# A change to a kernel

A Trainium2 kernel in Tile. Each change is traced through the code before it is run; then its result is given, and at the end why.

## The inputs

From the reference program:

~~~python
D_MODEL = 1024
BATCH = 1
SEQ = 256
DEPTH = 1
CONV_DIM = 1024
CONV_WIDTH = 3
DIFF_HEADS = 8
DIFF_HEAD_DIM = 64
DIFF_V_DIM = 2 * DIFF_HEAD_DIM
Q_BLOCK = 128
N_BUCKETS = 32
MAX_DISTANCE = 128
MEM_LEN = 256
CROSS_HEADS = 4
CROSS_HEAD_DIM = D_MODEL // CROSS_HEADS
PEER_HEADS = 8
N_KEYS = 128
N_EXPERTS = N_KEYS * N_KEYS
PEER_TOPK = 16
PEER_DK = 256
PEER_DK_HALF = PEER_DK // 2
PEER_CHUNK = 128
IN_SPLITS = [CONV_DIM, CONV_DIM, CONV_DIM,
             DIFF_HEADS * 2 * DIFF_HEAD_DIM,
             DIFF_HEADS * 2 * DIFF_HEAD_DIM,
             DIFF_HEADS * DIFF_V_DIM,
             D_MODEL, D_MODEL]
IN_COLS = sum(IN_SPLITS)
DEPTH_2 = 2
N_A = DEPTH_2 // 2
N_B = DEPTH_2 - N_A
HEAD_DIM = 64
MIX_WIDTH = D_MODEL
MEM_HEADS = 4
MEM_WIDTH = MEM_HEADS * HEAD_DIM
MAIN_WIDTH = MIX_WIDTH - MEM_WIDTH
POOL_WINDOWS = (2, 4, 8, 16)
POOL_GROUPS = len(POOL_WINDOWS)
POOL_GROUP_DIM = MAIN_WIDTH // POOL_GROUPS
SWA_Q_HEADS = MAIN_WIDTH // HEAD_DIM
WINDOW = 128
def setup_inputs(seed=0):
    out = dict(first_inputs(seed))
    for name, value in second_inputs(seed + 1).items():
        if name != "x":
            out[name + "_2"] = value
    return out
def setup_inputs(seed=0):
    import zlib
    import numpy as np
    out = dict(_drawn_inputs(seed))
    spreads = {}
    factors = {'lambda_q1': 5.273,
     'lambda_k2': 8.0,
     'subln_g': 6.29,
     'norm_cross_g': 8.0,
     'norm_mem_g': 8.0,
     'norm_ffn_g': 8.0,
     'w_pq': 3.941,
     'sub_keys': 3.964,
     'peer_u': 4.354,
     'peer_v': 3.938,
     'norm_mix_2': 4.254,
     'pool_scale_2': 4.228,
     'kv_norm_2': 8.0,
     'k_norm_2': 8.0,
     'q_norm_2': 23.104,
     'mem_norm_2': 8.0,
     'mem_q_norm_2': 8.0,
     'mem_k_norm_2': 8.0,
     'sinks_2': 64.0,
     'norm_mlp_2': 5.459}
    for name, (base, spread) in spreads.items():
        noise = np.random.default_rng([zlib.crc32(name.encode()), seed]).standard_normal(out[name].shape)
        drawn = base * np.exp(spread * noise) if base else spread * noise
        out[name] = __import__('jax').numpy.asarray(drawn.astype(out[name].dtype))
    for name, factor in factors.items():
        out[name] = (out[name] * factor).astype(out[name].dtype)
    return out
~~~

## The kernel

This version passes the check below. Parts that the changes do not touch are left out, as marked.

~~~python
import math
from contextlib import ExitStack
import concourse.bass as bass
import concourse.tile as tile
from concourse import mybir
from concourse._compat import with_exitstack
F32 = mybir.dt.float32
F32R = mybir.dt.float32r
F16 = mybir.dt.float16
I32 = mybir.dt.int32
U32 = mybir.dt.uint32
AF = mybir.ActivationFunctionType
OP = mybir.AluOpType
AX = mybir.AxisListType
P = 128
T = 256
KC = 8
NEG = -1e30
OUT = (6, 7, 0, 1, 2, 3, 4, 5)
QSLOT = (0, 3, 1, 4, 2, 5, 6, 9, 7, 10, 8, 11)
EARLY, LATE = ((0, 1, 2, 3, 4, 5), (6, 7)), ((0, 1, 4, 5), (2, 3), (6, 7))
PARTS = ((0, 32), (32, 56), (56, 92), (92, 128))
N_FIRST = 64
GSCALE = 2.0 ** 15
_FIELDS = (
    ("g_mix", 8), ("one", 1), ("ident", 128), ("iota", 128), ("blk", 2),
    ("g_cross", 8), ("g_mem", 8), ("g_ffn", 8), ("g_final", 8),
    ("conv", 24), ("subln", 1), ("lamv", 256), ("pool_scale", 6), ("g_kv", 8),
    ("g_mix2", 16), ("g_memn2", 16), ("g_mlp2", 16), ("kn", 1), ("qn", 1), ("mqn", 2), ("mkn", 2),
    ("sinks", 12),
)
OFF = {}
_o = 0
for _n, _w in _FIELDS:
    OFF[_n] = (_o, _o + _w)
    _o += _w
N_SMALL, N_FAST = _o, 8
def plan(main, units, new_first=False):
    n = max([len(main)] + [a + len(b) for a, b in units])
    rank = lambda f: f.rank
    out = []
    for i in range(n):
        now = sorted(((i - a, b) for a, b in units if 0 <= i - a < len(b)), key=lambda t: t[0])
        mid = sorted((f for k, b in (now if new_first else now[::-1]) for f in b[k][0]), key=rank)
        if i < len(main):
            main[i].mid += mid
            out.append(main[i])
        else:
            out += mid
        out += sorted((f for k, b in now for f in b[k][1]), key=rank)
    return out
def within(main, items, first=0, last=None):
    last = len(main) if last is None else last
    k, n = 0, last - first
    for i in range(n):
        want = (len(items) * (i + 1)) // n
        main[first + i].mid += items[k:want]
        k = want
    return main
@with_exitstack
def tile_two_blocks(ctx: ExitStack, tc: tile.TileContext, d: dict, outT: bass.AP):
    nc = tc.nc
    ctx.enter_context(tc.manual_schedule())
    sb = ctx.enter_context(tc.tile_pool(name="sb", bufs=1))
    pp = ctx.enter_context(tc.tile_pool(name="pp", bufs=1, space=bass.MemoryType.PSUM))
    V, S, TE = nc.vector, nc.scalar, nc.tensor
    hook = d.get("hook")
    if hook: V, S, TE = hook.wrap(V, 'DVE'), hook.wrap(S, 'Activation'), hook.wrap(TE, 'PE')
    WB, LB, RB = 3, 2, 4
    late = []
    def lin_ps(shape):
        return pp.tile(shape, F32, name="lin_ps", tag="lin", bufs=2)
    def acc_ps():
        return pp.tile([P, 2, 512], F32, name="acc_ps", tag="acc", bufs=2)
    def misc_ps(shape):
        return pp.tile(shape, F32, name="misc_ps", tag="misc", bufs=2)
    def tmp(n, tag="tmp", bufs=3, dt=F32):
        return sb.tile([P, n], dt, name=tag, tag=tag, bufs=bufs)
    def mul(out, a, b):
        V.tensor_tensor(out, a, b, op=OP.mult)
    def add(out, a, b):
        V.tensor_tensor(out, a, b, op=OP.add)
    def sub(out, a, b):
        V.tensor_tensor(out, a, b, op=OP.subtract)
    def stt(out, a, s, b, op0, op1):
        V.scalar_tensor_tensor(out, a, s, b, op0=op0, op1=op1)
    def acopy(out, a, scale=1.0):
        S.activation(out, a, AF.Copy, scale=scale)
    small = sb.tile([P, N_SMALL], F32, name="small")
    x = sb.tile([P, KC, T], F32, name="x")
    nc.scalar.dma_start(small[:, :N_FAST], d["small"][:, :N_FAST])
    nc.scalar.dma_start(small[:, N_FAST:], d["small"][:, N_FAST:])
    def C(name, i=0, n=None):
        a, b = OFF[name]
        return small[:, a + i:(b if n is None else a + i + n)]
    ident = C("ident")
    one = C("one")
    hA = [sb.tile([P, KC, T], F32R, name=f"hA{i}") for i in range(2)]
    acc = sb.tile([P, T], F32, name="acc")
    rbc = sb.tile([P, T], F32, name="rbc")
    def part(i, dt=F32):
        a, b = PARTS[i]
        return sb.tile([P, (b - a) * T], dt, name=f"part{i}", tag=f"part{i}", bufs=1)
    class Arena:
        def __init__(self, t):
            self.t, self.o = t, 0
        def take(self, *shape):
            n = math.prod(shape)
            v = self.t[:, self.o:self.o + n]
            self.o += n
            if len(shape) == 1:
                return v
            names = " ".join(f"a{i}" for i in range(len(shape)))
            return v.rearrange(f"p ({names}) -> p {names}", **{f"a{i}": s for i, s in enumerate(shape)})
    class Step:
        def __init__(self, run, src=None):
            self.mid, self.hold, self.rank = [], 0, 0
            self.run, self.src, self.label = run, src, getattr(run, 'label', run.__qualname__.split('.<locals>.')[-2])
    def flush():
        while late:
            late.pop(0)()
    def middle(step):
        for s in step.mid:
            s.run()
        flush()
        if hook: hook.label = step.label
    def execute(steps, loads, opening):
        lin = [s for s in steps if s.src is not None]
        state = {"load": 0, "hi": 0, "lo": 0}
        def upto(what, f, n):
            while state[what] < min(len(lin), n):
                f(lin[state[what]])
                state[what] += 1
        def load(s):
            s.raw = sb.tile([P, 1024], F32, name="raw", tag="raw", bufs=RB)
            nc.sync.dma_start(s.raw, s.src)
        def high(s):
            s.hi = sb.tile([P, 1024], F32R, name="whi", tag="whi", bufs=WB)
            acopy(s.hi, s.raw)
        def low(s):
            s.lo = sb.tile([P, 1024], F32R, name="wlo", tag="wlo", bufs=LB)
            sub(s.lo, s.raw, s.hi)
        done = 0
        for n in range(RB):
            loads[n]()
            upto("load", load, n + 1)
        for n in range(WB):
            opening[n]()
            upto("hi", high, n + 1)
            flush()
            upto("lo", low, min(n + 1, LB))
        upto("load", load, LB + RB)
        for s in steps:
            if hook: hook.label = s.label
            if s.src is None:
                s.run()
                flush()
                continue
            def ahead(n):
                upto("hi", high, n + WB)
                upto("lo", low, n + LB)
                upto("load", load, n + LB + RB)
            done += 1
            s.ahead = lambda n=0: ahead(done + n)
            s.run(s.hi, s.lo)
            if not s.hold:
                s.ahead()
            flush()
    def fm(w, c, act, evac, order=EARLY):
        passes = []
        for n in range(len(order) + 1):
            passes += [(k, a, 0) for a in range(2) for ks in order[n:n + 1] for k in ks]
            passes += [(k, 0, 1) for ks in order[max(n - 1, 0):n] for k in ks]
        def run(hi, lo):
            ws = [v.rearrange("p (k n) -> p k n", k=KC) for v in (hi, lo)]
            ps = lin_ps([P, T])
            for n, (k, a, b) in enumerate(passes):
                TE.matmul(ps, ws[a][:, k], act[b][:, k], start=n == 0, stop=n == 3 * KC - 1)
            middle(step)
            evac(c, ps)
        run.label = 'fm:' + evac.__qualname__.split('.<locals>.')[-1 if 'lambda' not in evac.__qualname__ else -2] + str(c)
        step = Step(run, w[c])
        return step
    def tm(w, u, act, evac):
        st = {}
        def half(h):
            def run(hi, lo):
                wh = hi.rearrange("p (k n) -> p k n", k=4)
                wl = lo.rearrange("p (k n) -> p k n", k=4)
                if h == 0:
                    st["ps"] = lin_ps([P, 2, T])
                ps = st["ps"]
                for k in range(4):
                    for tt in range(2):
                        a0 = act[0][:, 4 * h + k, tt * P:(tt + 1) * P]
                        TE.matmul(ps[:, tt], a0, wh[:, k], start=h == 0 and k == 0 and tt == 0, stop=False,
                                  skip_group_check=True)
                        TE.matmul(ps[:, tt], a0, wl[:, k], start=False, stop=False, skip_group_check=True)
                for k in range(4):
                    for tt in range(2):
                        a1 = act[1][:, 4 * h + k, tt * P:(tt + 1) * P]
                        TE.matmul(ps[:, tt], a1, wh[:, k], start=False, stop=h == 1 and k == 3, skip_group_check=True)
                middle(out[h])
                if h == 1:
                    evac(u, ps)
            return run
        out = [Step(half(h), w[u, h]) for h in range(2)]
        return out
    def split(hi, lo, src):
        acopy(hi, src)
        late.append(lambda: sub(lo, src, hi))
    def gain_split(dst, c, src, g):
        acopy(dst[0][:, c], src, scale=g)
        late.append(lambda: stt(dst[1][:, c], src, g, dst[0][:, c], OP.mult, OP.subtract))
    def rsqrt(ms):
        n = ms.shape[1]
        y, t = tmp(n, "rs_y", 4), tmp(n, "rs_t", 2)
        V.tensor_scalar(y.bitcast(I32), ms.bitcast(I32), -0.5, 1597463007.0, op0=OP.mult, op1=OP.add)
        for _ in range(3):
            stt(t, y, -0.5, y, OP.mult, OP.mult)
            mul(t, t, ms)
            stt(y, t, 1.5, y, OP.add, OP.mult)
        return y
    def spread_tokens(out, col):
        for tt in range(2):
            TE.transpose(out[:, tt * P:(tt + 1) * P], col(tt), ident)
    def token_sums(key, sq, chunks=1):
        ps = AT["sum", key] = misc_ps([P, 2])
        for tt in range(2):
            for c in range(chunks):
                a = sq[:, c, tt * P:(tt + 1) * P] if chunks > 1 else sq[:, tt * P:(tt + 1) * P]
                TE.matmul(ps[:, tt:tt + 1], a, one, start=c == 0, stop=c == chunks - 1)
    def add_square(c, src):
        t = acc if c == 0 else tmp(T, "t1k", 4)
        S.activation(t, src, AF.Square)
        if c:
            late.append(lambda: add(acc, acc, t))
    def fold(sq, n):
        add(sq[:, :n], sq[:, :n], sq[:, n:2 * n])
    def token_scale(key, eps=1e-6):
        ms = tmp(2, "ms", 2)
        V.tensor_scalar(ms, AT.pop(("sum", key)), 1.0 / 1024, eps, op0=OP.mult, op1=OP.add)
        y = rsqrt(ms)
        R[key] = sb.tile([P, 2], F32, name="r_" + key)
        V.tensor_copy(R[key], y)
    def token_row(key, bc):
        ps = misc_ps([P, T])
        spread_tokens(ps, lambda tt: R[key][:, tt:tt + 1].to_broadcast([P, P]))
        acopy(bc, ps)
    def scaled(r, s, name):
        q = sb.tile([P, 2], F32, name=name)
        V.tensor_scalar(q, r, s, None, op0=OP.mult)
        return q
    steps = []
    R, AT = {}, {}
    def do(f, *a):
        def run():
            if hook: hook.label = f.__name__ + str([q for q in a if isinstance(q, (int, str))])
            f(*a)
        run.label = f.__name__
        return Step(run)
    def ranked(rank, f):
        f.rank = rank
        return f
    def scale_unit(key, sq, bc=None, also=(), chunks=1):
        last = [do(token_scale, key)] + list(also)
        return ([([], [do(token_sums, key, sq, chunks)]), (last, [])]
                + ([([], [do(token_row, key, bc)])] if bc is not None else []))
    def dump(name, f):
        if "dbg_" + name in d:
            steps.append(do(lambda: nc.sync.dma_start(d["dbg_" + name], f())))
    a0 = Arena(part(0, F32R))
    r1 = [a0.take(KC, T) for _ in range(2)]
    r2 = [a0.take(KC, T) for _ in range(2)]
    a1 = Arena(part(1))
    kF = a1.take(KC, T)
    bias = a1.take(8, T)
    o_at = a1.take(KC, T)
    a2 = Arena(part(2))
    qF = a2.take(KC, T)
    vT = a2.take(2, 1024)
    thc = a2.take(KC, T)
    tha = a2.take(KC, T)
    upad = [a2.take(2 + T) for _ in range(2)]
    r2bc = a2.take(T)
    a3 = Arena(part(3))
    memx = a3.take(KC, T)
    ckF = a3.take(KC, T)
    m1 = ckF
    sq_m = ckF.rearrange("p c t -> p (c t)")
    cvT = a3.take(2, 1024)
    e_bufs = [a3.take(2, T) for _ in range(2)]
    s_bufs = [a3.take(2, T) for _ in range(2)]
    aT_bufs = [a3.take(2, T) for _ in range(2)]
    sq_a = a3.t[:, a3.o - 2048:a3.o].rearrange("p (c t) -> p c t", c=KC)
    def load_x(c):
        nc.sync.dma_start(x[:, c:c + 2], d["xT"][:, c:c + 2])
    def start_norm(n):
        if n < 2:
            for c in range(4 * n, 4 * n + 4):
                gain_split(hA, c, x[:, c], C("g_mix", c, 1))
        else:
            for c in (0, 4):
                S.activation(sq_a[:, c:c + 4], x[:, c:c + 4], AF.Square)
    def start_scales():
        mul(r2bc, rbc, rbc)
        R["r8"] = scaled(R["mix"], 0.125, "r8")
        V.memset(upad[0][:, 0:2], 0.0)
        V.memset(upad[1][:, 0:2], 0.0)
        t = tmp(128)
        lv = C("lamv").rearrange("p (a b n) -> p a b n", a=2, b=2)
        mul(t.rearrange("p (a n) -> p a n", a=2), lv[:, :, 0], lv[:, :, 1])
        l2 = tmp(2, "lam2", 1)
        V.tensor_reduce(l2, t.rearrange("p (a n) -> p a n", a=2), axis=AX.X, op=OP.add)
        S.activation(l2, l2, AF.Exp)
        nl = sb.tile([P, 1], F32, name="nlam")
        sub(nl, l2[:, 1:2], l2[:, 0:1])
        V.tensor_scalar(nl, nl, -(0.8 - 0.6 * math.exp(0.0)), None, op0=OP.add)
        R["nlam"] = nl
        sg = sb.tile([P, 1], F32, name="subg")
        V.tensor_scalar(sg, C("subln"), 1.0 - (0.8 - 0.6 * math.exp(0.0)), None, op0=OP.mult)
        R["subg"] = sg
    def mem_chunk(c):
        gain_split(r2, c, memx[:, c], C("g_mem", c, 1))
    def mem_square(n):
        S.activation(sq_m[:, 1024 * n:1024 * (n + 1)], memx[:, 4 * n:4 * n + 4], AF.Square)
    def ev_v(dst, rname):
        def f(u, ps):
            for tt in range(2):
                acopy(dst[:, tt, u * T:(u + 1) * T], ps[:, tt], scale=R[rname][:, tt:tt + 1])
        return f
    def ev_copy(dst):
        return lambda c, ps: acopy(dst[:, c], ps)
    def ev_k(dst, bc):
        return lambda c, ps: mul(dst[:, c], ps, bc())
    def ev_cc(c, ps):
        R["tcc"] = tmp(T, "t1k", 4)
        mul(R["tcc"], ps, r2bc)
    def ev_cx(c, ps):
        u = upad[c % 2]
        mul(u[:, 2:], ps, R["tcc"])
        cv = tmp(T, "t1k", 4)
        acopy(cv, u[:, 2:], scale=C("conv", 16 + c, 1))
        stt(cv, u[:, 1:1 + T], C("conv", 8 + c, 1), cv, OP.mult, OP.add)
        stt(cv, u[:, 0:T], C("conv", c, 1), cv, OP.mult, OP.add)
        R["cv"] = cv
    def ev_cb(c, ps):
        y = tmp(T)
        mul(y, ps, R["cv"])
        split(r1[0][:, c], r1[1][:, c], y)
    def ev_gc(c, ps):
        t = tmp(T)
        mul(t, ps, rbc)
        S.activation(t, t, AF.Tanh, scale=0.5)
        stt(thc[:, c], t, 1.0, rbc, OP.add, OP.mult)
    def ev_ga(c, ps):
        t = tmp(T)
        mul(t, ps, rbc)
        S.activation(tha[:, c], t, AF.Tanh, scale=0.5)
    def at_logits(h):
        ps = AT["l"] = acc_ps()
        for qb, o in ((1, 0), (0, T)):
            nk = P * (qb + 1)
            for c in range(2):
                TE.matmul(ps[:, c, o:o + nk], qF[c * 64:(c + 1) * 64, h, qb * P:(qb + 1) * P],
                          kF[c * 64:(c + 1) * 64, h, :nk], start=True, stop=True)
    def at_exps(h):
        nb, sm = tmp(4, "nb", 4), tmp(4, "sm", 4)
        for qb, o in ((1, 0), (0, T)):
            nk, s = P * (qb + 1), s_bufs[qb]
            stt(s[:, :, :nk], AT["l"][:, :, o:o + nk], R["r8"][:, qb:qb + 1],
                bias[:, h:h + 1, T - nk:].to_broadcast([P, 2, nk]), OP.mult, OP.add)
            V.tensor_reduce(nb[:, 2 * qb:2 * qb + 2], s[:, :, :nk], axis=AX.X, op=OP.max, negate=True)
            for c in range(2):
                n = 2 * qb + c
                S.activation(e_bufs[qb][:, c, :nk], s[:, c, :nk], AF.Exp, bias=nb[:, n:n + 1],
                             accum_out=sm[:, n:n + 1])
        AT["sm"] = sm
    def at_probs(h):
        sm = AT["sm"]
        V.reciprocal(sm, sm)
        s2_ = sm.rearrange("p (b c) -> p b c", b=2)[:, :, 1]
        mul(s2_, s2_, R["nlam"].to_broadcast([P, 2]))
        for qb in (1, 0):
            nk, s, e = P * (qb + 1), s_bufs[qb], e_bufs[qb]
            V.tensor_scalar(e[:, 1, :nk], e[:, 1, :nk], sm[:, 2 * qb + 1:2 * qb + 2], None, op0=OP.mult)
            stt(s[:, 0, :nk], e[:, 0, :nk], sm[:, 2 * qb:2 * qb + 1], e[:, 1, :nk], OP.mult, OP.add)
    def at_transpose(h):
        ps = misc_ps([P, 2, T])
        for qb in range(2):
            for kb in range(qb + 1):
                TE.transpose(ps[:, kb, qb * P:(qb + 1) * P], s_bufs[qb][:, 0, kb * P:(kb + 1) * P], ident)
        aT = aT_bufs[h % 2]
        acopy(aT[:, 0], ps[:, 0])
        acopy(aT[:, 1, P:], ps[:, 1, P:])
    ms_at = sb.tile([P, 16], F32, name="ms_at")
    def at_out(h):
        aT = aT_bufs[h % 2]
        ps = AT["o"] = misc_ps([P, T])
        TE.matmul(ps, vT[:, 0, h * P:(h + 1) * P], aT[:, 0], start=True, stop=False, skip_group_check=True)
        TE.matmul(ps[:, P:], vT[:, 1, h * P:(h + 1) * P], aT[:, 1, P:], start=False, stop=True,
                  skip_group_check=True)
    def at_square(h):
        V.tensor_copy(o_at[:, h], AT["o"])
        AT["sq"] = tmp(T, "t1k", 4)
        S.activation(AT["sq"], AT["o"], AF.Square)
    def at_sums(h):
        ps = AT["ss"] = misc_ps([P, 2])
        for tt in range(2):
            TE.matmul(ps[:, tt:tt + 1], AT["sq"][:, tt * P:(tt + 1) * P], one, start=True, stop=True)
    def at_mean(h):
        V.tensor_scalar(ms_at[:, 2 * h:2 * h + 2], AT["ss"], 1.0 / 128, 1e-5, op0=OP.mult, op1=OP.add)
    def at_scale():
        AT["r"] = rsqrt(ms_at)
    def at_row(h):
        ps = AT["row"] = misc_ps([P, T])
        spread_tokens(ps, lambda tt: AT["r"][:, 2 * h + tt:2 * h + tt + 1].to_broadcast([P, P]))
    def at_norm(h):
        y = tmp(T)
        stt(y, AT["row"], R["subg"], o_at[:, h], OP.mult, OP.mult)
        split(r2[0][:, h], r2[1][:, h], y)
# ... lines 422 to 442 left out
    def ev_convout(c, ps):
        mul(m1[:, c], ps, thc[:, c])
    def ev_attnout(c, ps):
        t = tmp(T)
        stt(t, tha[:, c], 1.0, ps, OP.add, OP.mult)
        add(t, t, m1[:, c])
        split(r1[0][:, c], r1[1][:, c], t)
    def ev_mix(c, ps):
        stt(x[:, c], ps, 0.5, x[:, c], OP.mult, OP.add)
        gain_split(hA, c, x[:, c], C("g_cross", c, 1))
        add_square(c, x[:, c])
# ... lines 454 to 468 left out
    def cross_scales():
        R["rx16"] = scaled(R["cross"], 1.0 / 16, "r_cross16")
    def softmax_rows(ps, scales, nb_scale, e):
        nb, sm = tmp(2, "nb", 4), tmp(2, "sm", 4)
        V.tensor_reduce(nb, ps[:, :, :T], axis=AX.X, op=OP.max, negate=True)
        mul(nb, nb, nb_scale)
        for i in range(2):
            S.activation(e[:, i], ps[:, i, :T], AF.Exp, bias=nb[:, i:i + 1], scale=scales[i],
                         accum_out=sm[:, i:i + 1])
        return sm
    def divide_rows(e, sm):
        V.reciprocal(sm, sm)
        for i in range(2):
            V.tensor_scalar(e[:, i], e[:, i], sm[:, i:i + 1], None, op0=OP.mult)
    def cr_logits(h):
        ps = AT["l"] = acc_ps()
        for tt in range(2):
            for k in range(2):
                TE.matmul(ps[:, tt, :T], qF[:, 2 * h + k, tt * P:(tt + 1) * P], ckF[:, 2 * h + k],
                          start=k == 0, stop=k == 1)
    def cr_exps(h):
        AT["cr", h] = softmax_rows(AT["l"], [R["rx16"][:, tt:tt + 1] for tt in range(2)], R["rx16"], e_bufs[h % 2])
    def cr_probs(h):
        divide_rows(e_bufs[h % 2], AT["cr", h])
    def cr_turn(h):
        tr_pair(e_bufs[h % 2], aT_bufs[h % 2])
    def tr_pair(e, dst):
        ps = acc_ps()[:, 0].rearrange("p (m t) -> p m t", m=2)
        for tt in range(2):
            for m in range(2):
                TE.transpose(ps[:, m, tt * P:(tt + 1) * P], e[:, tt, m * P:(m + 1) * P], ident)
        acopy(dst, ps)
    def cr_out(h):
        for j in range(2):
            ps = AT["o", j] = misc_ps([P, T])
            for m in range(2):
                TE.matmul(ps, cvT[:, m, h * T + j * P:h * T + (j + 1) * P], aT_bufs[h % 2][:, m],
                          start=m == 0, stop=m == 1)
    def cr_split(h):
        for j in range(2):
            split(r1[0][:, 2 * h + j], r1[1][:, 2 * h + j], AT["o", j])
# ... lines 510 to 512 left out
    units = [(2, scale_unit("cross", acc, also=[do(cross_scales)]))]
    for h, (a, b) in enumerate(((4, 10), (8, 16), (14, 22), (19, 23))):
        units += [(a, [([], [do(cr_logits, h)]), ([do(cr_exps, h)], []), ([do(cr_probs, h)], []),
                       ([], [do(cr_turn, h)])]), (b, [([], [do(cr_out, h)]), ([do(cr_split, h)], [])])]
    steps += plan(main, units)
    def ev_co(c, ps):
        add(x[:, c], ps, x[:, c])
        gain_split(r2, c, x[:, c], C("g_ffn", c, 1))
        add_square(c, x[:, c])
# ... lines 522 to 540 left out
    iota4 = sb.tile([P, P, 4], F16, name="iota4")
    ij16 = rbc.bitcast(F16).rearrange("p (a t) -> p a t", a=2)
    g16 = acc.bitcast(F16).rearrange("p (a t) -> p a t", a=2)
    g_lo = sb.tile([P, T], F32, name="g_lo")
    top_i = tp_u = sh_u = None
    def peer_scales():
        nonlocal top_i, tp_u, sh_u
        u = tmp(2 * T, "two", 2, U32)
        top_i = u[:, 0:T].rearrange("p (c k) -> p c k", c=16)
        tp_u, sh_u = u[:, T:T + P].rearrange("p (h k) -> p h k", h=8), u[:, T + P:]
        nc.gpsimd.dma_start(keys, d["keysT"])
        V.tensor_copy(iota4, C("iota").unsqueeze(2).to_broadcast([P, P, 4]))
    def hf_chunk(c):
        t = tmp(T)
        stt(t, x[:, c], C("g_ffn", c, 1), rbc, OP.mult, OP.mult)
        split(hA[0][:, c], hA[1][:, c], t)
    def ev_pq(c, ps):
        acopy(qP[:, c], ps)
    def pq_scores(c):
        ps = misc_ps([P, 2, P])
        for tt in range(2):
            TE.matmul(ps[:, tt], qP[:, c, tt * P:(tt + 1) * P], keys[:, c], start=True, stop=True)
        for tt in range(2):
            acopy(sc[tt][:, c], ps[:, tt], scale=R["ffn"][:, tt:tt + 1])
# ... lines 565 to 573 left out
    def open_part(i):
        a, b = PARTS[i]
        st[i] = part(i).rearrange("p (i t) -> p i t", t=T)
    def where(c):
        for i, (a, b) in enumerate(PARTS):
            if a <= c < b:
                return st[i][:, c - a]
    def tk_keys(tt, c):
        v, i, s = top_v[:, c], top_i[:, c], sc[tt][:, c]
        V.max(v[:, 0:8], s)
        V.max_index(i[:, 0:8], v[:, 0:8], s)
        V.match_replace(s2, v[:, 0:8], s, -3e38)
        V.max(v[:, 8:16], s2)
        V.max_index(i[:, 8:16], v[:, 8:16], s2)
    def tk_cand(tt):
        v4 = top_v.rearrange("p (h c) k -> p h c k", c=2)
        v1, v2 = v4[:, :, 0], v4[:, :, 1]
        add(cand[:, :, 0:16], v2, v1[:, :, 0:1].to_broadcast([P, 8, 16]))
        for h in range(8):
            add(cand[:, h, 16:72].rearrange("p (a b) -> p a b", a=7),
                v1[:, h, 1:8].unsqueeze(2).to_broadcast([P, 7, 8]),
                v2[:, h, 0:8].unsqueeze(1).to_broadcast([P, 7, 8]))
        add(cand[:, :, 72:80], v1[:, :, 8:16], v2[:, :, 0:1].to_broadcast([P, 8, 8]))
    def tk_top(h):
        v, i, s = tv[:, h], tp_u[:, h], cand[:, h]
        V.max(v[:, 0:8], s)
        V.max_index(i[:, 0:8], v[:, 0:8], s)
        V.match_replace(s2[:, 0:80], v[:, 0:8], s, -3e38)
        V.max(v[:, 8:16], s2[:, 0:80])
        V.max_index(i[:, 8:16], v[:, 8:16], s2[:, 0:80])
    def tk_gates():
        e3 = ee.rearrange("p (h k) -> p h k", h=8)
        sub(e3, tv, tv[:, :, 0:1].to_broadcast([P, 8, 16]))
        S.activation(ee, ee, AF.Exp)
        sm = tmp(8, "gsum", 1)
        V.tensor_reduce(sm, e3, axis=AX.X, op=OP.add)
        V.reciprocal(sm, sm)
        mul(e3, e3, sm.unsqueeze(2).to_broadcast([P, 8, 16]))
# ... lines 612 to 626 left out
    def tk_tables(c):
        f4 = top_i.rearrange("p (h c) k -> p c k h", c=2)[:, c]
        V.tensor_copy(tab.rearrange("p (a h n) -> p a h n", a=16, h=8),
                      f4.unsqueeze(3).to_broadcast([P, 16, 8, 4]))
# ... lines 631 to 646 left out
    def tk_floats():
        for n in range(2):
            V.tensor_copy(fl[n], d16[:, n])
    def tk_turn():
        AT["tk"] = ps = misc_ps([P, 3, P])
        for n, src in enumerate((fl[0], fl[1], ee)):
            TE.transpose(ps[:, n], src, ident)
    def tk_turned(tt):
        cols, ps = slice(tt * P, (tt + 1) * P), AT["tk"]
        acopy(ij16[:, :, cols], ps[:, 0:2])
        acopy(g16[:, 0, cols], ps[:, 2], scale=GSCALE)
        stt(g_lo[:, cols], ps[:, 2], GSCALE, g16[:, 0, cols], OP.mult, OP.subtract)
    def topk(tt, first, last):
        items = [(10, do(tk_keys, tt, c)) for c in range(16)] + [(10, do(tk_cand, tt))]
        items += [(8, do(tk_top, h)) for h in range(8)] + [(6, do(tk_gates)), (9, do(tk_decode))]
        items += [(w, do(tk_gather, c, s)) for c in range(2) for s, w in enumerate((15, 11, 24))] + [(2, do(tk_floats))]
        total, at, by = sum(w for w, _ in items), 0, [[] for _ in range(last - first)]
        for w, f in items:
            at += w
            by[(at * (last - first) - 1) // total].append(f)
        return [(first, [(b, []) for b in by]), (last, [([], [do(tk_turn)]), ([do(tk_turned, tt)], [])])]
    prog = {"chunks": 0, "tokens": 0}
    GW = {}
    def ev_u(c, ps):
        t0, a = prog["tokens"], where(c)
        if t0 < T:
            S.activation(a[:, t0:], ps[:, t0:], AF.Gelu)
        if t0:
            g = tmp(T)
            S.activation(g[:, :t0], ps[:, :t0], AF.Gelu)
            stt(a[:, :t0], a[:, :t0], 1.0 / GSCALE, g[:, :t0], OP.mult, OP.mult)
        prog["chunks"] = c + 1
    def gate_hot(q):
        ts_ = slice(4 * q, 4 * q + 4)
        hot = []
        for a in range(2):
            h = tmp(T, "t1k", 4).bitcast(F16).rearrange("p (i n) -> p i n", n=4)
            V.tensor_tensor(h, iota4, ij16[:, a, ts_].unsqueeze(1).to_broadcast([P, P, 4]), op=OP.is_equal)
            hot.append(h)
        gj = tmp(1024, "two", 2, F16).rearrange("p (a i n) -> p a i n", a=2, n=4)
        mul(gj[:, 0], hot[1], g16[:, 0, ts_].unsqueeze(1).to_broadcast([P, P, 4]))
        GW[q] = hot, gj
    def gate_low(q):
        hot, gj = GW[q]
        for n in range(4):
            acopy(gj[:, 1, :, n], hot[1][:, :, n], scale=g_lo[:, 4 * q + n:4 * q + n + 1])
    def gate_sum(q):
        if q % 2 == 0:
            GW["ps"] = acc_ps().rearrange("p a (b i) -> p (a b) i", i=P)
        (i_hot, _), gj = GW.pop(q)
        for n in range(4):
            o = GW["ps"][:, 4 * (q % 2) + n]
            for a in range(2):
                TE.matmul(o, gj[:, a, :, n], i_hot[:, :, n], start=a == 0, stop=a == 1, skip_group_check=True)
    def gate_store(q):
        n, t0 = prog["chunks"], 8 * (q // 2)
        w = GW["ps"].rearrange("p t i -> p i t")
        for i, (a, b) in enumerate(PARTS):
            m = min(max(n, a), b)
            if m > a:
                o = st[i][:, 0:m - a, t0:t0 + 8]
                stt(o, w[:, a:m], 1.0 / GSCALE, o, OP.mult, OP.mult)
            if m < b:
                acopy(st[i][:, m - a:b - a, t0:t0 + 8], w[:, m:b])
        prog["tokens"] = t0 + 8
# ... lines 712 to 731 left out
    def wa_split(c):
        w = tmp(2 * T, "two", 2, F32R)
        wa[c] = w[:, :T], w[:, T:]
        split(wa[c][0], wa[c][1], where(c))
# ... lines 736 to 753 left out
    B = {}
    def open_b():
# ... lines 756 to 766 left out
        B["gains"] = g = sb.tile([P, KC + 3], F32, name="gains")
# ... lines 768 to 770 left out
        B["gf2"] = g2 = sb.tile([P, KC, 2], F32, name="gf2")
        V.memset(g2, 1.0)
        mul(g2[:, :, 1], C("g_final"), C("g_final"))
        B["nsink"] = sb.tile([P, 12], F32, name="nsink")
# ... lines 775 to 794 left out
    def mem2_chunk(c):
        S.activation(B["sqm"][:, c * T:(c + 1) * T], B["mem"][:, c], AF.Square)
        for l in range(2):
            gain_split(B["p0"] if l == 0 else B["p1"], c, B["mem"][:, c], C("g_memn2", 8 * l + c, 1))
    def head_sums(key, vals):
        n = len(vals)
        ps = AT["hs", key] = AT["free"].rearrange("p (t n) -> p t n", t=2) if key == "qc" else misc_ps([P, 2, 2 * n])
        for c in range(n):
            for tt in range(2):
                TE.matmul(ps[:, tt, 2 * c:2 * c + 2], AT["sq", key][c][:, tt * P:(tt + 1) * P], C("blk"),
                          start=True, stop=True, skip_group_check=True)
    def head_squares(key, vals):
        AT["sq", key] = [tmp(T, "t1k", 4) for _ in vals]
        for c, v in enumerate(vals):
            S.activation(AT["sq", key][c], v(), AF.Square)
    def head_scales(key, rkey, n):
        rcol, a = R[rkey], AT["hs", key]
        r2 = tmp(2, "hs_r2", 2)
        stt(r2, rcol, 1.0 / 64, rcol, OP.mult, OP.mult)
        ms = tmp(16, "hs_ms", 2)[:, :2 * n]
        m3 = ms.rearrange("p (t n) -> p t n", t=2)
        for tt in range(2):
            V.tensor_scalar(m3[:, tt], a[:, tt], r2[:, tt:tt + 1], 1e-6, op0=OP.mult, op1=OP.add)
        y = rsqrt(ms)
        R["h", key] = r = sb.tile([P, 2, n], F32, name="rh_" + key)
        mul(r, y.rearrange("p (t n) -> p t n", t=2), rcol.unsqueeze(2).to_broadcast([P, 2, n]))
    def head_unit(key, rkey, vals, pause=0):
        first, sums = do(head_squares, key, vals), do(head_sums, key, vals)
        return (([([first], []), ([], [sums])] if pause else [([first], [sums])])
                + [([do(head_scales, key, rkey, 2 * len(vals))], [])])
# ... lines 825 to 827 left out
        def wide():
            AT["wide"] = []
            for c in range(2):
                w = tmp(2 * P, "tmp").rearrange("p (t h n) -> p t h n", t=2, h=2)
                V.tensor_copy(w, R["h", key][:, :, first + 2 * c:first + 2 * c + 2].unsqueeze(3).to_broadcast([P, 2, 2, 64]))
                AT["wide"].append(w)
        def rows():
            ps = AT["rows"] = misc_ps([P, 2, T])
            for c in range(2):
                spread_tokens(ps[:, c], lambda tt: AT["wide"][c][:, tt].rearrange("p h n -> p (h n)"))
        def fin():
            for c in range(2):
                stt(vals[c](), vals[c](), B["gains"][:, gain:gain + 1], AT["rows"][:, c], OP.mult, OP.mult)
        head, (scales, _) = head_unit(key, rkey, list(others) + vals)
        return [head, (scales + [do(wide)], []), ([], [do(rows)]), ([do(fin)], [])]
    def ev_to(name, *sub_):
        def f(c, ps):
            a = B[name]
            for i in sub_:
                a = a[i]
            acopy(a[:, c], ps)
        return f
    def ev_tokens(name, l, rkey):
        def f(u, ps):
            a = B[name] if l is None else B[name][l]
            for tt in range(2):
                acopy(a[:, tt], ps[:, tt], scale=R[rkey][:, tt:tt + 1])
        return f
    def later(name):
        return LateB(B, name)
# ... lines 858 to 867 left out
    def ot_evac(tt):
        V.tensor_copy(B["ot"][:, tt, :512], wa["ps"][tt][:, 0])
        acopy(B["ot"][:, tt, 512:], wa["ps"][tt][:, 1])
    def ot_turn():
        AT["ot"] = [acc_ps() for _ in range(2)]
        for c in range(KC):
            ps = AT["ot"][c // 4][:, (c % 4) // 2, (c % 2) * T:(c % 2 + 1) * T]
            for tt in range(2):
                TE.transpose(ps[:, tt * P:(tt + 1) * P], B["ot"][:, tt, c * P:(c + 1) * P], ident)
    def ot_add(n):
        add(x[:, 2 * n:2 * n + 2], AT["ot"][n // 2][:, n % 2].rearrange("p (c t) -> p c t", c=2), x[:, 2 * n:2 * n + 2])
    def ot_split(c):
        gain_split(hA, c, x[:, c], B["gains"][:, c:c + 1])
    def ot_square(n):
        S.activation(B["sq"][:, 4 * n:4 * n + 4], x[:, 4 * n:4 * n + 4], AF.Square)
    def ot_sums():
        ps = AT["ots"] = misc_ps([P, 2, 2])
        for tt in range(2):
            for c in range(KC):
                TE.matmul(ps[:, tt], B["sq"][:, c, tt * P:(tt + 1) * P], B["gf2"][:, c], start=c == 0, stop=c == KC - 1,
                          skip_group_check=True)
    def ot_scales():
        m, r = tmp(4, "ot_m", 1), tmp(2, "ot_r", 1)
        s1, s2_ = AT["ots"][:, :, 0], AT["ots"][:, :, 1]
        V.tensor_scalar(m[:, 0:2], s1, 1.0 / 1024, 1e-6, op0=OP.mult, op1=OP.add)
        V.reciprocal(r, m[:, 0:2])
        mul(r, r, s2_)
        V.tensor_scalar(m[:, 2:4], r, 1.0 / 1024, 1e-6, op0=OP.mult, op1=OP.add)
        y = rsqrt(m)
        for key in ("final", "mix2_0"):
            R[key] = sb.tile([P, 2], F32, name="r_" + key)
        V.tensor_copy(R["final"], y[:, 0:2])
        mul(R["mix2_0"], y[:, 0:2], y[:, 2:4])
    def final_chunk(c):
        stt(x[:, c], x[:, c], C("g_final", c, 1), acc, OP.mult, OP.mult)
    def me_logits(l, c):
        ps = AT["ml", c] = acc_ps()
        for i in range(2):
            o = i * 64
            for tt in range(2):
                TE.matmul(ps[:, i, tt * T:(tt + 1) * T], B["qm"][o:o + 64, c, tt * P:(tt + 1) * P],
                          B["mk"][l][o:o + 64, c], start=tt == 0, stop=tt == 1, skip_group_check=True)
    def me_exps(key, c):
        ps = AT["ml", c].rearrange("p i (t m) -> p (i t) m", t=2)
        r = R["h", key][:, :, 2 * c:2 * c + 2]
        nb, sm = tmp(4, "nb", 4), tmp(4, "sm", 4)
        V.tensor_reduce(nb, ps, axis=AX.X, op=OP.max, negate=True)
        mul(nb.rearrange("p (i t) -> p t i", i=2), nb.rearrange("p (i t) -> p t i", i=2), r)
        for i in range(2):
            for tt in range(2):
                n = 2 * i + tt
                S.activation(B["me"][c][:, n], ps[:, n], AF.Exp, bias=nb[:, n:n + 1], scale=r[:, tt, i:i + 1],
                             accum_out=sm[:, n:n + 1])
        AT["me", c] = sm
    def me_probs(c):
        sm, e = AT["me", c], B["me"][c]
        V.reciprocal(sm, sm)
        for n in range(4):
            V.tensor_scalar(e[:, n], e[:, n], sm[:, n:n + 1], None, op0=OP.mult)
    def me_turn(c):
        ps = acc_ps()
        for i in range(2):
            for tt in range(2):
                for m in range(2):
                    o = m * T + tt * P
                    TE.transpose(ps[:, i, o:o + P], B["me"][c][:, 2 * i + tt, m * P:(m + 1) * P], ident)
        acopy(B["mT"][c].rearrange("p (i m) t -> p i (m t)", i=2), ps)
    def me_out(l, c):
        ps = AT["mo", c] = misc_ps([P, T])
        for i in range(2):
            h = 2 * c + i
            for m in range(2):
                TE.matmul(ps[i * 64:(i + 1) * 64], B["mv"][l][:, m, h * 64:(h + 1) * 64], B["mT"][c][:, 2 * i + m],
                          start=m == 0, stop=m == 1, skip_group_check=True)
    def me_split(c):
        split(B["p0"][0][:, 6 + c], B["p0"][1][:, 6 + c], AT["mo", c])
    def mem_att(l, c, key):
        return [([], [do(me_logits, l, c)]), ([do(me_exps, key, c)], []), ([do(me_probs, c)], []),
                ([], [do(me_turn, c)]), ([], [do(me_out, l, c)]), ([do(me_split, c)], [])]
    GRP = ((0, 0), (0, 1), (1, 1), (2, 2), (2, 3), (3, 3))
    def ev_main(u, ps):
        for tt in range(2):
            acopy(B["uT"][:, tt, u * T:(u + 1) * T], ps[:, tt], scale=R["mix2_0"][:, tt:tt + 1])
    def pool_means(u):
        ps = misc_ps([P, 2, T])
        for j in range(2):
            c = 2 * u + j
            g0, g1 = GRP[c]
            for g, lo, hi in ((g0, 0, P),) if g0 == g1 else ((g0, 0, 64), (g1, 64, P)):
                f = slice(c * P + lo, c * P + hi)
                TE.matmul(ps[lo:hi, j], B["uT"][:, 0, f], B["pm"][:, g, 0:T], start=True, stop=False,
                          skip_group_check=True)
                TE.matmul(ps[lo:hi, j, P:], B["uT"][:, 1, f], B["pm"][:, g, T:], start=False, stop=True,
                          skip_group_check=True)
        acopy(B["q"][:, 2 * u:2 * u + 2], ps)
    def pool_mix(pair):
        AT["po"] = acc_ps()
        for oc in range(3):
            kcs = ((0, 1), (0, 1, 2), (1, 2))[oc]
            first = 7 * pair + (0, 2, 5)[oc]
            ps = AT["po"][:, oc // 2, (oc % 2) * T:(oc % 2 + 1) * T]
            for n, k in enumerate(kcs):
                TE.matmul(ps, B["pw"][:, first + n], B["q"][:, 3 * pair + k], start=n == 0 and oc != 1,
                          stop=n == len(kcs) - 1, skip_group_check=True)
    def pool_split(pair):
        for oc in range(3):
            c, ps = 3 * pair + oc, AT["po"][:, oc // 2, (oc % 2) * T:(oc % 2 + 1) * T]
            gain_split(B["p0"], c, ps, C("pool_scale", c, 1))
    def pool_unit(pair):
        return [([], [do(pool_mix, pair)]), ([do(pool_split, pair)], [])]
    def ev_out(c, ps):
        add(x[:, c], ps, x[:, c])
        gain_split(hA, c, x[:, c], C("g_mlp2", c, 1))
        add_square(c, x[:, c])
    def panels(w, act, last_evac):
        n, st_ = w.shape[0], {}
        def part_(k, o, hi, lo):
            h = act(k)
            ps = st_["ps"][o // 4][:, (o % 4) // 2, (o % 2) * T:(o % 2 + 1) * T]
            c = slice(o * P, (o + 1) * P)
            TE.matmul(ps, hi[:, c], h[0], start=k == 0 and o % 2 == 0, stop=False, skip_group_check=True)
            TE.matmul(ps, hi[:, c], h[1], start=False, stop=False, skip_group_check=True)
            TE.matmul(ps, lo[:, c], h[0], start=False, stop=k == n - 1, skip_group_check=True)
        def evac(o, m):
            ps = st_["ps"][o // 4][:, (o % 4) // 2].rearrange("p (c t) -> p c t", c=2)[:, o % 2:o % 2 + m]
            add(x[:, o:o + m], ps, x[:, o:o + m])
            flush()
            last_evac(o, m)
# ... lines 996 to 1009 left out
                    def parts(k, *os_):
                        for o in os_:
                            part_(k, o, *((hi, lo) if k == n - 1 else st_["w"]))
# ... lines 1013 to 1031 left out
        def ev_up(c, ps):
            if c < LAG - 1:
                acopy(B["q"][:, c], ps)
            else:
                up_split(c, ps)
        def up_split(c, a):
            t, q = tmp(T), tmp(T)
            stt(t, a, 0.0, rbc, OP.max, OP.mult)
            h = hid[c] = [B["p1"][i][:, c % KC] for i in range(2)]
            S.activation(h[0], t, AF.Square)
            mul(q, t, t)
            late.append(lambda: sub(h[1], q, h[0]))
        def up_late(c):
            up_split(c, B["q"][:, c])
            flush()
# ... lines 1047 to 1055 left out
    LAG = 5
# ... lines 1057 to 1075 left out
    def ev_down0(o, n):
        for c in range(o, o + n):
            gain_split(hA, c, x[:, c], C("g_mix2", 8 + c, 1))
# ... lines 1079 to 1084 left out
    def kv_split(c):
        gain_split(B["p1"], c, x[:, c], C("g_kv", c, 1))
    def sw_logits(c):
        if c < 3:
            ps = acc_ps()
            AT["sl", c] = [ps[:, i] for i in range(2)]
        else:
            AT["sl", c] = [AT.pop("spare") if (c, i) == (3, 0) else misc_ps([P, 3 * P]) for i in range(2)]
        for i in range(2):
            o = i * 64
            for qb, at in ((1, 0), (0, T)):
                nk = P * (qb + 1)
                TE.matmul(AT["sl", c][i][:, at:at + nk], B["q"][o:o + 64, c, qb * P:(qb + 1) * P], B["k"][o:o + 64, c // 3, :nk],
                          start=qb == 1, stop=qb == 0, skip_group_check=True)
    def sw_exps(c, key, n):
# ... lines 1100 to 1103 left out
        for qb, at in ((1, 0), (0, T)):
# ... lines 1105 to 1108 left out
            V.tensor_reduce(nb[:, 2 * qb:2 * qb + 2], s[:, :, :nk], axis=AX.X, op=OP.max, negate=True)
        V.tensor_tensor(n2, n2, nsink, op=OP.min)
        add(e2, sink, n2)
        for qb, at in ((1, 0), (0, T)):
# ... lines 1113 to 1118 left out
    def sw_probs(c):
        sm, es = AT["sw", c]
        add(sm, sm, es)
        V.reciprocal(sm, sm)
        for qb, at in ((1, 0), (0, T)):
            nk, s = P * (qb + 1), B["s"][c % 4][:, :, at:at + P * (qb + 1)]
            for i in range(2):
                r = sm[:, 2 * qb + i:2 * qb + i + 1]
                V.tensor_scalar(s[:, i, :nk], s[:, i, :nk], r, None, op0=OP.mult)
    def sw_turn(c):
        for i in range(2):
            ps = lin_ps([P, 2, T])
            for qb in range(2):
                for kb in range(qb + 1):
                    o = kb * P + (0 if qb else T)
                    TE.transpose(ps[:, kb, qb * P:(qb + 1) * P], B["s"][c % 4][:, i, o:o + P], ident)
            acopy(B["aT"][c % 4][i][:, 0], ps[:, 0])
            acopy(B["aT"][c % 4][i][:, 1, P:], ps[:, 1, P:])
    def sw_out(c):
        ps = AT["so", c] = lin_ps([P, T])
        for i in range(2):
            kv = QSLOT[2 * c + i] // 3
            o = ps[i * 64:(i + 1) * 64]
            TE.matmul(o, B["v"][:, 0, kv * 64:(kv + 1) * 64], B["aT"][c % 4][i][:, 0], start=True, stop=False,
                      skip_group_check=True)
            TE.matmul(o[:, P:], B["v"][:, 1, kv * 64:(kv + 1) * 64], B["aT"][c % 4][i][:, 1, P:], start=False,
                      stop=True, skip_group_check=True)
    def sw_split(c):
        split(B["p0"][0][:, c], B["p0"][1][:, c], AT["so", c])
    def swa(c, key, n):
        turn = [([do(sw_probs, c)], []), ([], [do(sw_turn, c)])] if c < 3 else [([do(sw_probs, c)], [do(sw_turn, c)])]
        return [([], [do(sw_logits, c)]), ([do(sw_exps, c, key, n)], [])] + turn + [
                ([], [do(sw_out, c)]), ([do(sw_split, c)], [])]
    def spare():
        AT["spare"] = ps = misc_ps([P, 512])
        AT["free"] = ps[:, 3 * P:3 * P + 12]
    qs = [lambda c=c: B["q"][:, c] for c in range(6)]
    def x_square(n):
        S.activation(B["sq"][:, 4 * n:4 * n + 4], x[:, 4 * n:4 * n + 4], AF.Square)
# ... lines 1158 to 1163 left out
    at = ((8, "qb", 0),) + at[1:]
    units += [(n, swa(c, *key)) for c, (n, *key) in enumerate(at)]
    def ev_out1(o, n):
        for c in range(o, o + n):
            gain_split(hA, c, x[:, c], C("g_mlp2", 8 + c, 1))
# ... lines 1169 to 1172 left out
    def ev_down1(o, n):
        nc.sync.dma_start(outT[o:o + n].rearrange("c p t -> p c t"), x[:, o:o + n])
    steps += mlp(1, ev_down1)
    execute(steps, [lambda c=c: load_x(c) for c in range(0, KC, 2)], [lambda n=n: start_norm(n) for n in range(WB)])
class LateB:
    def __init__(self, B, name, get=None):
        self.get = get or (lambda: B[name])
    def __getitem__(self, i):
        return self.get()[i]
def _layout(inputs):
    import numpy as np
    def c(a):
        return np.ascontiguousarray(np.asarray(a), dtype=None)
    def fm(w):
        n = w.shape[1] // P
        return c(w.reshape(KC, P, n, P).transpose(2, 1, 0, 3).reshape(n, P, 1024))
    def tmw(w):
        u = w.shape[1] // T
        return c(w.reshape(2, 4, P, u, T).transpose(3, 0, 2, 1, 4).reshape(u, 2, P, 1024))
    def tok(a):
        return c(np.asarray(a).reshape(T, KC, P).transpose(2, 1, 0))
# ... lines 1194 to 1196 left out
    w = i["w_in"][0]
    for n, name in enumerate(("cb", "cc", "cx", "q", "k", "v", "gc", "ga")):
        part = w[:, n * 1024:(n + 1) * 1024]
        out["w_" + name] = tmw(part) if name == "v" else fm(part)
# ... lines 1201 to 1222 left out
    for g in range(4):
        for t in range(T):
            n = min(t + 1, 2 << g)
            pm[g, t + 1 - n:t + 1, t] = f32(1) / f32(n)
            pm[g, t, t] -= f32(1)
# ... lines 1228 to 1252 left out
    def put(name, a):
        lo, hi = OFF[name]
        s[:, lo:hi] = a
    def cols(g):
        return np.asarray(g).reshape(-1, P).T
# ... lines 1258 to 1275 left out
def kernel(**inputs):
# ... lines 1277 to 1282 left out
    for name, a in lay.items():
        arrays[f"in_{name}_dram"] = a
        aps[name] = nc.dram_tensor(f"in_{name}_dram", a.shape, mybir.dt.from_np(a.dtype), kind="ExternalInput").ap()
    out = nc.dram_tensor("out_0_dram", (KC, P, T), F32, kind="ExternalOutput").ap()
# ... lines 1287 to 1292 left out
~~~

## The check

Each version is built for the chip and then run in the instruction-level simulator with its race detector on. The run must end, and the outputs must be finite and agree with the reference within bounds. A version can fail by a data race, a semaphore race, a deadlock, NaN or inf, wrong values, a read of memory that it has not written, or a refusal by the build. The simulator fills memory that was never written with NaN and refuses most reads of bytes that still belong to an earlier tile. Tile gives a tile its slot at its first write; tiles of one tag take their slots in the order in which the code first writes them, while other ready work may be reordered; a deadlock over slots is found when the kernel is built.

## Change 1, to the kernel above

~~~diff
--- before.py
+++ after.py
@@ -66,7 +66,7 @@
     V, S, TE = nc.vector, nc.scalar, nc.tensor
     hook = d.get("hook")
     if hook: V, S, TE = hook.wrap(V, 'DVE'), hook.wrap(S, 'Activation'), hook.wrap(TE, 'PE')
-    WB, LB, RB = 3, 2, 4
+    WB, LB, RB = 3, 3, 3
     late = []
     def lin_ps(shape):
         return pp.tile(shape, F32, name="lin_ps", tag="lin", bufs=2)
~~~

### Trace

1. The diff has one hunk, with one line: `WB, LB, RB = 3, 2, 4` becomes `3, 3, 3`.
   - `WB` is unchanged. It sets the `whi` slots and the opening trips.
   - `LB` goes from 2 to 3. It sets the `wlo` slots and the lead of `low`.
   - `RB` goes from 4 to 3. It sets the `raw` slots, the lead of `load` together with `LB`, and the trip count of `for n in range(RB)`.
   - No PSUM tag, semaphore or shape changes.

2. Space. Each of the three tags holds `[P, 1024]` 4-byte tiles, which is 4096 bytes per partition. Before there were 3 + 2 + 4 = 9 slots, or 36864 bytes. After there are 3 + 3 + 3 = 9 slots, also 36864 bytes. The total is unchanged, so this closes.

3. Weight slots in the opening. Does any tile take a slot too early?
   - The first loop issues `load` for streamed steps 0, 1 and 2, into raw slots 0, 1 and 2.
   - The second loop runs `upto("hi", high, n + 1)` and then `upto("lo", low, min(n + 1, LB))`. Trips 0, 1 and 2 make hi0/lo0, hi1/lo1 and hi2/lo2.
   - `upto("load", load, LB + RB)` then raises the loads to 6. Loads 3, 4 and 5 reuse the raw slots of 0, 1 and 2, whose readers `high` and `low` were all issued before.
   - No reader of an old raw tile follows its replacement, so the opening has no slot cycle.

4. Weight slots in the steady state. For the streamed step of index j, `done` is j + 1 when `s.ahead()` runs after its body.
   - `high` reaches index j + 3. It takes the `whi` slot of j, whose matmuls are already issued.
   - `low` reaches index j + 3. It takes the `wlo` slot of j, also finished.
   - `load` reaches index j + 6. It takes the raw slot of j + 3, whose `high` and `low` were issued just before in the same `ahead`.
   - With j = 0: hi3, lo3, load6. With j = 10: hi13, lo13, load16. At the end `min(len(lin), n)` clips every count.
   - The steps with `hold` set sit in partly omitted `panels`, so where the `s.ahead()` that they skip is made up for cannot be checked here.

5. The other use of `RB`. The loop is:
   `for n in range(RB): loads[n](); upto("load", load, n + 1)`.
   The list passed in is `[lambda c=c: load_x(c) for c in range(0, KC, 2)]`. With `KC = 8`, c takes 0, 2, 4 and 6, so the list has four entries. Each runs `nc.sync.dma_start(x[:, c:c + 2], d["xT"][:, c:c + 2])`.
   - Trip 0 writes x chunks 0 and 1.
   - Trip 1 writes chunks 2 and 3.
   - Trip 2 writes chunks 4 and 5.
   - The old trip 3 wrote chunks 6 and 7. It no longer runs.

6. Does another printed line call `loads[3]` or fill `x[:, 6:8]` first? After that loop, `execute` uses `loads` nowhere. `load_x` has no other printed caller. The writers of `x` in `ev_mix`, `ev_co`, `ot_add` and `ev_out` all belong to later steps, and each reads the old `x` in the same instruction. The opening runs before any entry of `steps`, so a left-out step could not supply these bytes in time. The allocation `x = sb.tile([P, KC, T], F32, name="x")` writes nothing.

7. First reader of chunks 6 and 7. `opening[0]` runs `start_norm(0)` over chunks 0 to 3, all loaded. `opening[1]` runs `start_norm(1)`, `for c in range(4 * n, 4 * n + 4)`, so chunks 4 to 7. For c = 6, `gain_split(hA, c, x[:, c], C("g_mix", c, 1))` issues `acopy(dst[0][:, c], src, scale=g)`. That ScalarE read covers x bytes no instruction has written. The deferred `stt` on VectorE reads them again at `flush()`. `start_norm(2)` squares `x[:, 4:8]` as well. The finding is certain on every schedule, because the missing DMA does not exist at all.

8. Consequence if the run were to go on. The bytes are filled with NaN, which enters `hA[0][:, 6]`, every projection that contracts over k = 6 and 7, and the token sums through `sq_a`. NaN would therefore follow from the same cause, but the read of unwritten memory comes first.

9. The `opening` list is built by `range(WB)` with `WB` still 3, so `opening[0..2]` all exist and all run. `range(RB)` being shorter than the list raises no index error, so the build has no printed reason to stop there.

10. Weighing. The weight rotation holds in the printed lines and the space is unchanged. The one certain fault is that `RB` also counts the loads of x, so the fourth, chunks 6 and 7, is dropped and `start_norm(1)` reads those bytes unwritten. The forecast is a failure by a read of never-written memory, with NaN spreading as the next symptom.

Verdict before the run: it reads memory that it has not written, or goes out of bounds (chance of passing: 2 in 100).

### Result

The version read memory that it had not written, or went out of bounds.

~~~text
RuntimeError: Attempt to read data for sbuf tensor x_64 (id: 7) accessed memory that's uninitialized
~~~

## Trying a fix

Steps 5 to 7 already found this fault. The tensor x_64 in the message is the tile `x`; the bytes are chunks 6 and 7, dropped with `loads[3]`. The trip count must follow `loads`, while the raw loads stay capped at `RB`.

~~~diff
--- before.py
+++ after.py
@@ -142,7 +142,7 @@
             sub(s.lo, s.raw, s.hi)
         done = 0
-        for n in range(RB):
+        for n in range(len(loads)):
             loads[n]()
-            upto("load", load, n + 1)
+            upto("load", load, min(n + 1, RB))
         for n in range(WB):
             opening[n]()
~~~

All four `load_x` calls now run before `opening[0]`. The fourth trip issues no weight load, so no raw slot is retaken before its `high` and `low` exist. The space stays at nine 4096-byte slots. `wlo` now rotates exactly as `whi` does, three slots with lead three, which should carry the held steps in the partly omitted `panels` too. The remaining risk is a left-out line that depends on the old `LB` or `RB`, which looks small. Chance of passing: 90 in 100.

The patched version passed the check.

The run confirms that with all four `load_x` calls issued the version passes with `WB`, `LB` and `RB` all at 3; the patched version was not run on a chip. The patch cures the fault, since the missing bytes are now written, and gives up no part of the change. The cap at `RB` was not tested apart from the new trip count. The forecast's view of the held steps rests partly on left-out lines of `panels`.

## Why change 1 failed

The rule is that every byte an instruction such as the ScalarE activation of step 7 reads must be written before that read. Here `RB` had two jobs: it sized the `raw` slots and set the lead of their loads, and it also counted the loads of x, whose number comes from `KC`. Before the change `RB = 4` equalled the length of `loads`, and only that coincidence protected these lines. On a chip (not run) the code shows that no transfer would bring in a quarter of x, so whatever SBUF held would enter `hA` and the projections. The chip would therefore compute from bytes that are not the input.

The trace in hindsight. The forecast before the run was right. Step 5 decided it by counting four entries in the list against three trips, and step 7 holds on the first reader. Step 4 left the `hold` steps open because `panels` is partly left out. The failing run stopped on the missing x data and settles nothing there; the patched version keeps the same three constants and leaves the unseen lines as they were, so its pass covers them in the simulator. Step 8's spread of NaN stays not run.

To carry over. When a constant that sizes a tile pool changes, find every loop bounded by it, and compare each trip count with the length of the list that the loop indexes: a shorter count drops loads without an index error.
